# A change to a kernel

A Trainium2 kernel in raw Bass. Each change is traced through the code before it is run; then its result is given, and at the end why.

## The inputs

From the reference program:

~~~python
D_MODEL = 1024
BATCH = 1
SEQ = 512
DEPTH = 1
CONV_WIDTH = D_MODEL // 2
CONV_KERNEL = 31
N_HEADS = 8
HEAD_DIM = 64
ATT_WIDTH = N_HEADS * HEAD_DIM
N_BRANCH = 2
D_FF = -(-8 * D_MODEL // (3 * 256)) * 256
IN_COLS = 2 * CONV_WIDTH + 3 * ATT_WIDTH + N_BRANCH * D_MODEL
Q_BLOCK = 128
EPS = 1e-6
RET_HEADS = 8
RET_HEAD_DIM = 64
RET_WIDTH = RET_HEADS * RET_HEAD_DIM
RET_CHUNK = 128
MLA_HEADS = 8
MLA_NOPE_DIM = 64
MLA_ROPE_DIM = 32
MLA_V_DIM = 64
MLA_Q_RANK = 256
MLA_KV_RANK = 128
MLA_WIDTH = MLA_HEADS * MLA_V_DIM
MIX_WIDTH = RET_WIDTH + MLA_WIDTH
IN_WIDTH = 4 * RET_WIDTH + MLA_Q_RANK + MLA_KV_RANK + MLA_ROPE_DIM
D_FF_2 = 2816
CONV_WIDTH_2 = 3
ROPE_BASE = 10000.0
_drawn_inputs = setup_inputs
def setup_inputs(seed=0):
    out = dict(first_inputs(seed))
    for name, value in second_inputs(seed + 1).items():
        if name != "x":
            out[name + "_2"] = value
    return out
def setup_inputs(seed=0):
    import zlib
    import numpy as np
    out = dict(_drawn_inputs(seed))
    spreads = {}
    factors = {'pre_mix_g': 3.869,
     'post_mix_g': 3.693,
     'pre_ffn_g': 3.872,
     'post_ffn_g': 5.016,
     'conv_b': 4.258,
     'conv_ln_g': 6.907,
     'conv_ln_b': 7.653,
     'attn_norm_w_2': 3.933,
     'ret_gn_w_2': 8.0,
     'mla_q_norm_w_2': 8.0,
     'mla_kv_norm_w_2': 8.0,
     'ffn_norm_w_2': 13.995,
     'conv_b_2': 27.351,
     'final_norm_w_2': 8.355}
    for name, (base, spread) in spreads.items():
        noise = np.random.default_rng([zlib.crc32(name.encode()), seed]).standard_normal(out[name].shape)
        drawn = base * np.exp(spread * noise) if base else spread * noise
        out[name] = __import__('jax').numpy.asarray(drawn.astype(out[name].dtype))
    for name, factor in factors.items():
        out[name] = (out[name] * factor).astype(out[name].dtype)
    return out
~~~

## The kernel

This version passes the check below. Parts that the changes do not touch are left out, as marked.

~~~python
from contextlib import ExitStack
import numpy as np
import concourse.bass as bass
from concourse import mybir
F32 = mybir.dt.float32
F32R = mybir.dt.float32r
I32 = mybir.dt.int32
ACT = mybir.ActivationFunctionType
ALU = mybir.AluOpType
AX = mybir.AxisListType
P = 128
S = 512
D = 1024
DC = D // P
FF = 2816
FC = FF // P
HEADS = 8
PAIRS = HEADS // 2
HD = 64
QB = S // P
EPS = 1e-6
MLA_SCALE = (64 + 32) ** -0.5
NEG = -1e30
TAPS = 32
PAD = TAPS - 1
STAGES = [
    ("glu", 4, 8), ("qk", 4, 8), ("val", 2, 8), ("gate", 8, 8),
    ("att_out", 4, 4), ("conv_out", 4, 4), ("mix_out", 4, 8),
    ("ffn_in0", 8, 8), ("ffn_out0", 4, 8), ("ffn_in1", 8, 8), ("ffn_out1", 4, 8), ("ffn_in2", 6, 8), ("ffn_out2", 4, 6),
    ("ret_qk", 4, 8), ("ret_val", 2, 8), ("latent", 2, 8), ("ret_gate", 2, 8),
    ("up_v", 2, 1), ("up_q", 4, 2), ("up_k", 2, 1), ("mix_out2", 4, 8),
    ("up0", 8, 8), ("down0", 4, 8), ("up1", 8, 8), ("down1", 4, 8), ("up2", 6, 8), ("down2", 4, 6),
]
FFN_PARTS = [8, 8, 6]
# ... lines 35 to 42 stand in the diff
           ("ffn_norm_w_2", DC), ("conv_w_2", 3 * 2 * FC), ("conv_b_2", 2 * FC), ("final_norm_w_2", DC)]
VEC, N_VEC = {}, 0
for _name, _n in VECTORS:
    VEC[_name] = N_VEC
    N_VEC += _n
MATS = ["ident", "tri", "ones_neg", "mask_kq", "mask_qk", "ones", "block_mean"]
SMALL = {"eps": 0, "freq_ret": 1, "sign_ret": 2, "freq_mla": 3, "sign_mla": 4, "log_gamma": 5}
N_SMALL = 16
BLOCK_AT = [0, 512, 1024, 896]
BLOCK_W = [S - kb * P for kb in range(QB)]
ZW = 1280
ROW_AT = [896, 1024, 512, 0]
ROW_W = [(t + 1) * P for t in range(QB)]
HALVES = [(0, 512), (512, ZW)]
NORMS = {}
_q = 0
for _e, (_name, _n) in enumerate([("pre_mix", 8), ("conv_ln", 4), ("post_mix", 8), ("pre_ffn", 8), ("post_ffn", 8),
                                  ("attn2", 8), ("c_kv", 1), ("c_q", 2), ("ffn2", 8), ("final", 8)]):
    NORMS[_name] = (_e, _q, _n)
    _q += _n
ADDED_NORMS = ["pre_mix", "conv_ln", "post_mix", "post_ffn", "ffn2", "final"]
MADE = {"pre_mix": 0, "conv": 8, "pre_ffn": 12, "attn2": 20, "lat": 28, "gn": 31, "ffn2": 35}
MAGIC = 1.5 * 2.0 ** 23
TWO_PI = [6.28125, float(np.float32(0.0019350051879882812)), 2 * np.pi - 6.28125 - float(np.float32(0.0019350051879882812))]
# ... lines 67 to 79 left out
def positive(v):
    return not isinstance(v, int) or v > 0
def build(nc, dram, out):
    st = plan()
    off = [16512]
    def fixed(name, shape, dt=F32):
        size = int(np.prod(shape[1:])) * 4
        t = nc.alloc_sbuf_tensor_at(name, shape, dt, offset=off[0])
        off[0] += (size + 31) // 32 * 32
        return t
    x = fixed("x", [P, DC, S])
    h_hi, h_lo = (fixed(f"h_{p}", [P, DC, S], F32R) for p in ("hi", "lo"))
    raw = [fixed(f"raw{s}", [P, 8, 256]) for s in range(2)]
    w_hi = [fixed(f"w_hi{s}", [P, 8, 256], F32R) for s in range(2)]
    w_lo = [fixed(f"w_lo{s}", [P, 8, 256], F32R) for s in range(2)]
    vec, small = fixed("vec", [P, N_VEC]), fixed("small", [P, N_SMALL])
    mod, gain, c_act = fixed("mod", [P, 6 * DC]), fixed("gain", [P, 4, DC]), fixed("c_act", [P, DC])
    spare = fixed("spare", [P, 2])
    row_stat = fixed("row_stat", [P, 2, 16])
    rounded = fixed("rounded", [P, 5, P], F32R)
    ident, ones, block_mean = fixed("ident", [P, P]), fixed("ones", [P, P]), fixed("block_mean", [P, P])
    ident_r, tri_r, ones_neg_r, mask_kq_r, mask_qk_r = (rounded[:, k, :] for k in range(5))
    BASE = off[0]
    ROOM = 229344 - BASE
    def at(name, kb, shape, dt=F32):
        size = int(np.prod(shape[1:])) * 4
# ... lines 106 to 112 stand in the diff
    ada_acc = [at(f"ada_acc_{s}", 29 + s / 2, [P, P]) for s in range(2)]
    conv_tmp = at("conv_tmp", 30, [P, S])
    gates = at("gates", 32, [P, 2 * DC, S])
    u = at("u", 64, [P, 4, PAD + S])
    conv3 = at("conv3", 72.5, [P, S])
    stage_hi = at("stage_hi", 74.5, [P, 3, S], F32R)
    stage_lo = at("stage_lo", 80.5, [P, 3, S], F32R)
    t_hi, t_lo = at("t_hi", 86.5, [P, ZW], F32R), at("t_lo", 91.5, [P, ZW], F32R)
    ada_raw = [at(f"ada_raw{s}", 96.5 + 4 * s, [P, 8, P]) for s in range(2)]
    glu_sig = [at(f"glu_sig{s}", 92.5 + 2 * s, [P, S]) for s in range(2)]
    sq = [at(f"sq{s}", 74.5 + 2 * s, [P, S]) for s in range(2)]
    sq_sum = at("sq_sum", 78.5, [P, S])
    rs = at("rs", 80.5, [P, S])
    t_n = [at(f"t_n{s}", 82.5 + 2 * s, [P, S]) for s in range(2)]
    h_f = [at(f"h_f{s}", 86.5 + 2 * s, [P, S]) for s in range(2)]
    mean, ln_ms = at("mean", 90.5, [P, S]), at("ln_ms", 92.5, [P, S])
    mid_hi, mid_lo = at("mid_hi", 0, [P, DC, S], F32R), at("mid_lo", 16, [P, DC, S], F32R)
    y = at("y", 32, [P, DC, S])
    act_a = [at(f"act_a{s}", 48 + 2 * s, [P, S]) for s in range(2)]
    act_b = [at(f"act_b{s}", 52 + 2 * s, [P, S]) for s in range(2)]
    act_p = [at(f"act_p{s}", 56 + 2 * s, [P, S]) for s in range(2)]
    cos_ret, sin_ret, cos_mla, sin_mla = (at(n, 61 + 2 * k, [P, S]) for k, n in
                                          enumerate(["cos_ret", "sin_ret", "cos_mla", "sin_mla"]))
# ... lines 136 to 153 left out
    names = """in_const in_mats in_round in_vec in_x0 in_x1 in_lag in_pos ada_f0 ada_f1 ada_f2 ada_f3 ada_f4 ada_f5 ada_f6 ada_f7 ada_a0 ada_a1 raw_full0 raw_full1
        rounded c_act ada0_prod ada0_tree shift0_sum ada0_step scale0_sum mod0_cols mod0_done gain_first pads gain_done
        w_hi_done w_lo_done tile_done group_free
# ... lines 157 to 168 left out
    with ExitStack() as ctx:
        sem = {n: ctx.enter_context(nc.semaphore(n)) for n in names}
        psum = ctx.enter_context(nc.psum_tensor("psum", [P, 8 * S], F32))
        bank = [psum[:, b * S:(b + 1) * S] for b in range(8)]
# ... lines 173 to 176 left out
        raw_full = [sem["raw_full0"], sem["raw_full1"]]
        ada_full = [sem["ada_a0"], sem["ada_a1"]]
        block = ctx.enter_context(nc.Block())
        def col(name, k=0, n=1):
            return vec[:, bass.ds(VEC[name] + k, n)]
        def scol(name, k=0):
            return small[:, bass.ds(SMALL[name] + k, 1)]
        def rstds(name):
            return NORMS[name][0] + (PAIRS if name in ("ffn2", "final") else 0)
        def chunk(t, k, rows=slice(0, P)):
            return t[rows, bass.ds(k, 1), :].rearrange("p a n -> p (a n)")
        def pair_v(t):
            return t.rearrange("p (b n) -> p b n", b=QB)
        @block.sync
        def _(sp):
            sp.dma_start(small[:, :], dram["small"]).then_inc(sem["in_const"], 16)
            sp.dma_start(vec[:, :], dram["vec"]).then_inc(sem["in_vec"], 16)
            def load(stage, k, slot):
                g = stage.g0 + k
                if positive(g - 1):
                    sp.wait_ge(sem["w_lo_done"], g - 1)
                sp.dma_start(raw[slot][:, 0:stage.kc, :].rearrange("p k n -> p (k n)"),
                             dram["w_" + stage.name][bass.ds(k, 1)].rearrange("g p n -> p (g n)")).then_inc(raw_full[slot], 16)
# ... lines 200 to 207 stand in the diff
                def body(i):
                    for s in range(2):
                        load(stage, 2 * i + s, s)
                        for r in range(per):
                            load_ada(ada + (2 * i + s) * per + r, r if per > 1 else s)
                with sp.Fori(0, stage.n // 2) as i:
                    body(i)
            def load_first(*chunks):
                for c in chunks:
                    for half in range(2):
                        sp.dma_start(ada_first[:, 2 * c + half], dram["ada"][half * DC + c]).then_inc(sem[f"ada_f{c}"], 16)
            for t, k in ((ident, 0), (ones, 5), (block_mean, 6)):
                sp.dma_start(t[:, :], dram["mats"][:, k, :]).then_inc(sem["in_mats"], 16)
            load_first(0, 1, 2, 3)
            for half in range(2):
                part = slice(half * DC // 2, (half + 1) * DC // 2)
                sp.dma_start(x[:, part, :], dram["x"][:, part, :]).then_inc(sem[f"in_x{half}"], 16)
# ... lines 225 to 232 stand in the diff
                load(st["glu"], k, k % 2)
                load_ada(k, k % 2)
            stage_loads(st["qk"], 4, 2)
            stage_loads(st["val"], 12, 2)
            stage_loads(st["gate"], 16, 2)
            stage_loads(st["att_out"])
            stage_loads(st["conv_out"])
            stage_loads(st["mix_out"])
            stage_loads(st["ffn_in0"])
            sp.wait_ge(sem["made_lo"], MADE["attn2"])
            sp.dma_start(pos_i[:, :], dram["positions"].to_broadcast([P, S])).then_inc(sem["in_pos"], 16)
            for name in ["ffn_out0", "ffn_in1", "ffn_out1", "ffn_in2", "ffn_out2"]:
                stage_loads(st[name])
            sp.wait_ge(sem["mid_lo_done"], 8 + FC)
            sp.dma_start(lag[:, :], dram["lag"]).then_inc(sem["in_lag"], 16)
            for name in ["ret_qk", "ret_val", "latent", "ret_gate", "up_v", "up_q", "up_k", "mix_out2",
                         "up0", "down0", "up1", "down1", "up2", "down2"]:
                stage_loads(st[name])
            for k in range(DC):
                sp.wait_ge(sem["fin_done"], k + 1)
                sp.dma_start(out[:, k], y[:, k]).then_inc(sem["out_done"], 16)
            sp.wait_ge(sem["out_done"], 16 * DC)
        @block.tensor
        def _(pe):
# ... lines 257 to 272 left out
            def tile(stage, slot, t, x_hi, x_lo, k0=0, rows=False, ready=None, passes=range(PASSES)):
                ps, kc = bank[2 * slot + t], stage.kc
                for r in range(2 if rows else 1):
                    for n in passes:
                        w, xv = ((w_hi, x_hi), (w_lo, x_hi), (w_hi, x_lo))[n]
# ... lines 278 to 289 left out
            def first_group(stage, x_hi, x_lo, k0, ready):
                for k in range(stage.kc):
                    if k >= ready[2]:
                        pe.wait_ge(sem[ready[0]], ready[1] + k - ready[2] + 1)
                    for t in range(2):
                        for n, (w, xv) in enumerate(((w_hi, x_hi), (w_lo, x_hi), (w_hi, x_lo))):
# ... lines 296 to 299 left out
            def weights(g):
                pe.wait_ge(sem["w_lo_done"], g + 1)
# ... lines 302 to 318 left out
                if ready:
                    group(begin, 0, True)
                    group(begin, 1)
                    begin += 1
                if begin < end:
                    with pe.Fori(begin, end) as i:
                        group(i, 0)
                        group(i, 1)
            def scores(zz, q_rows, k_rows, q_at, k_at, hi, lo, start_mask):
                for kb in range(QB):
                    a, w = BLOCK_AT[kb], BLOCK_W[kb]
                    for n, (kk, qq) in enumerate(((hi, hi), (hi, lo), (lo, hi))):
                        last = mm(zz[:, a:a + w], kk[k_rows, k_at, kb * P:(kb + 1) * P], qq[q_rows, q_at, kb * P:S],
                                  start=(n == 0 and kb < 3), stop=(n == 2), skip_group_check=True)
                    if start_mask:
                        last = mm(zz[:, a:a + P], ident_r, mask_kq_r, start=False, stop=True, skip_group_check=True)
                return last
            def values(o, vs_hi, vs_lo, v_at, p_hi, p_lo):
                for kb in range(QB):
                    a, w = BLOCK_AT[kb], BLOCK_W[kb]
                    for n, (vv, aa) in enumerate(((vs_hi, p_hi), (vs_hi, p_lo), (vs_lo, p_hi))):
                        last = mm(o[:, kb * P:S], vv[:, v_at, kb * P:(kb + 1) * P], aa[:, a:a + w],
                                  start=(n == 0 and kb == 0), stop=(n == 2 and kb == QB - 1), skip_group_check=True)
# ... lines 342 to 349 stand in the diff
                if c in SCALE_SUMS:
                    pe.wait_ge(sem["scale0_sum"], SCALE_SUMS.index(c) + 1)
                if c in SHIFT_SUMS:
                    pe.wait_ge(sem["shift0_sum"], SHIFT_SUMS.index(c) + 1)
                for at_col, tile_at, parts in ((DC + c, 2 * c + 1, 2 if c in SCALE_SUMS else DC), (c, 2 * c, 1 if c in SHIFT_SUMS else DC)):
                    for k in range(parts):
                        last = mm(mod_ps[:, at_col:at_col + 1], ada_first[:, tile_at, k, :], c_act[:, k:k + 1] if parts == DC else ones[:, 0:1],
                                  start=(k == 0), stop=(k == parts - 1))
                last.then_inc(sem["mod0_cols"], 1)
            def first_products(g, k):
                if k == 0:
                    weights(g)
                if g == 0:
                    pe.wait_ge(sem["made_lo"], MADE["pre_mix"] + k + 1)
                for t in range(2):
                    for n, (w, xv) in enumerate(((w_hi, h_hi), (w_lo, h_hi), (w_hi, h_lo))):
                        last = mm(bank[2 * g + t], w[g][:, k, t * P:(t + 1) * P], xv[:, k, :],
                                  start=(n == 0 and k == 0), stop=(n == 2 and k == DC - 1))
                    if k == DC - 1:
                        last.then_inc(sem["tile_done"], 1)
            for c in range(4):
                first_columns(c)
            stat_sum("pre_mix")
            first_products(0, 0)
            first_columns(4)
            for k in range(1, 4):
                first_products(0, k)
            first_columns(5)
            first_products(0, 4)
            first_products(1, 0)
            first_columns(6)
            first_products(1, 1)
            first_products(0, 5)
            first_products(1, 2)
            first_columns(7)
            first_products(1, 3)
            first_products(0, 6)
# ... lines 387 to 393 stand in the diff
            gemm(st["qk"], h_hi, h_lo, ada=4, per=2)
            gemm(st["val"], h_hi, h_lo, rows=True, ada=12, per=2)
            def head(i, s):
                rows, n = slice(HD * s, HD * s + HD), 2 * i + s
                for r in range(2):
                    mod_column(16 + n * 2 + r, r)
                if s == 0:
                    pe.wait_ge(sem["qk_lo"], 2 * i + 2)
                scores(z, rows, rows, 0, 1, stage_hi, stage_lo, True).then_inc(sem["z_done"], 1)
                weights(st["gate"].g0 + n)
                tile(st["gate"], s, 0, h_hi, h_lo)
                tile(st["gate"], s, 1, h_hi, h_lo, passes=range(1))
                pe.wait_ge(sem["spl_done"], 2 * n + 2)
                for kb in range(QB):
                    a, w = BLOCK_AT[kb], BLOCK_W[kb]
                    for part in (t_hi, t_lo):
                        last = mm(z[:, a:a + w], tri_r, part[:, a:a + w], start=False, stop=True, skip_group_check=True)
                        for later in range(kb + 1, QB):
                            a2, w2 = BLOCK_AT[later], BLOCK_W[later]
                            last = mm(z[:, a + w - w2:a + w], ones_neg_r, part[:, a2:a2 + w2], start=False, stop=True,
                                      skip_group_check=True)
                last.then_inc(sem["cum_done"], 1)
                tile(st["gate"], s, 1, h_hi, h_lo, passes=range(1, PASSES))
# ... lines 417 to 529 left out
        def _(act):
# ... lines 531 to 535 left out
            def split_hi(stage, k, slot, half):
                g = stage.g0 + k
                act.wait_ge(raw_full[slot], 16 * (stage.g0 // 2 + half + 1))
                if positive(g - 1):
                    act.wait_ge(sem["tile_done"], 2 * g - 2)
                A(w_hi[slot][:, 0:stage.kc, :], raw[slot][:, 0:stage.kc, :], ACT.Copy).then_inc(sem["w_hi_done"], 1)
            def run(stage, evac):
                def step(i, s, final=False):
                    def ahead():
                        if not (final and s):
                            split_hi(stage, 2 * i + s + 1, 1 - s, i + s)
                        elif stage.next:
                            split_hi(stage.next, 0, 0, 0)
# ... lines 549 to 554 left out
                elif n > 2:
# ... lines 556 to 591 left out
                if func is not None:
                    if m >= 2:
                        act.wait_ge(sem["made_lo"], m - 1)
                    A(h_f[m % 2][:, :], src[:, :], func, bias=shift).then_inc(sem["hf_done"], 1)
                    hf[0] += 1
                    act.wait_ge(sem["hf_done"], hf[0])
                    src, shift = h_f[m % 2], None
                if shift is None:
                    A(dst, src[:, :], ACT.Copy).then_inc(sem["made_hi"], 1)
                else:
                    A(dst, src[:, :], ACT.Identity, bias=shift).then_inc(sem["made_hi"], 1)
            act.wait_ge(sem["in_vec"], 16)
            A(c_act[:, :], col("c", 0, DC), ACT.Silu).then_inc(sem["c_act"], 1)
            act.wait_ge(sem["c_act"], 1)
            def first_products(c):
                act.wait_ge(sem[f"ada_f{c}"], 32)
                for k in range(DC):
                    part = ada_first[:, 2 * c, k, :]
                    last = A(part, part, ACT.Copy, scale=c_act[:, k:k + 1])
                last.then_inc(sem["ada0_prod"], 1)
            nc.scalar.preload_act_table_set("natural_log_exp_and_others")
            for c in SHIFT_SUMS[:3]:
                first_products(c)
# ... lines 615 to 623 stand in the diff
                if c == 5:
                    split_hi(st["glu"], 1, 1, 0)
                act.wait_ge(sem["mod0_done"], c + 1)
                made(MADE["pre_mix"] + c, h_hi[:, c, :], mod[:, c:c + 1])
            act.wait_ge(sem["in_round"], 16)
            A(rounded[:, :, :], const_raw[:, :, :], ACT.Copy).then_inc(sem["rounded"], 1)
            def glu(i, s, k, ahead):
                if k == 0:
                    split_hi(st["glu"], 2, 0, 1)
                elif k > 1:
                    ahead()
                arrived(st["glu"], k, 1)
                if positive(k - 1):
                    act.wait_ge(sem["group_free"], k - 1)
                A(glu_sig[s][:, :], bank[2 * s + 1], ACT.Sigmoid).then_inc(sem["sig_done"], 1)
            def qk(i, s, k, ahead):
                ahead()
                arrived(st["qk"], k, 0)
                A(qkT[:, 2 * k, :], bank[2 * s], ACT.Copy)
                arrived(st["qk"], k, 1)
                free(st["qk"], k, lambda: A(qkT[:, 2 * k + 1, :], bank[2 * s + 1], ACT.Copy))
            def rows_of(stage, dst):
                def evac(i, s, k, ahead):
                    ahead()
                    cols = slice(256 * k, 256 * k + 256)
                    arrived(stage, k, 0)
                    A(dst[:, 0:2, cols], bank[2 * s].rearrange("p (b n) -> p b n", b=2), ACT.Copy)
                    arrived(stage, k, 1)
                    free(stage, k, lambda: A(dst[:, 2:4, cols], bank[2 * s + 1].rearrange("p (b n) -> p b n", b=2), ACT.Copy))
                return evac
            run(st["glu"], glu)
# ... lines 655 to 698 left out
            def att_out(i, s, k, ahead):
# ... lines 700 to 704 left out
                elif k == 1:
                    squares("conv_ln", lambda c: (u[:, c, PAD:PAD + S], conv_tmp[:, :], conv3[:, :])[max(0, c - 1)],
                            lambda c: act.wait_ge(sem["xc_done"], c + 1))
                elif k == 2:
                    norm_rstd("conv_ln", 4 * P)
                else:
                    for c in range(4):
                        made(MADE["conv"] + c, h_hi[:, c, :], col("conv_ln_b", c), ACT.Silu)
# ... lines 713 to 749 left out
            for c in range(DC):
                made(MADE["pre_ffn"] + c, h_hi[:, c, :], mod[:, 3 * DC + c:3 * DC + c + 1])
# ... lines 752 to 787 left out
            def ret_pair(stage, i0, beside):
                def evac(_, slot, k, ahead):
                    i = i0 + k
                    for s in range(2):
# ... lines 792 to 796 left out
                        elif i < PAIRS - 1:
# ... lines 798 to 919 left out
            def conv_gated(stage, part):
                def evac(i, s, k, ahead):
# ... lines 922 to 925 left out
                    for t, buf in ((0, act_a[s]), (1, act_b[s])):
                        arrived(stage, k, t)
                        A(buf[:, :], bank[2 * s + t], ACT.Identity, scale=col("conv_w_2", 2 * 2 * FC + t * FC + chan),
                          bias=col("conv_b_2", t * FC + chan)).then_inc(sem["ident_done"], 1)
# ... lines 930 to 941 left out
        def _(dve):
            tt, ts, stt = nc.vector.tensor_tensor, nc.vector.tensor_scalar, nc.vector.scalar_tensor_tensor
            taps = [0]
            def less(out_lo, full, high):
                return tt(out_lo, full, high.bitcast(F32), ALU.subtract)
            def split_lo(stage, k, slot):
                dve.wait_ge(sem["w_hi_done"], stage.g0 + k + 1)
                less(w_lo[slot][:, 0:stage.kc, :], raw[slot][:, 0:stage.kc, :], w_hi[slot][:, 0:stage.kc, :]
                     ).then_inc(sem["w_lo_done"], 1)
            def run(stage, evac):
                def step(i, s, final=False):
                    def ahead():
                        if not (final and s):
                            split_lo(stage, 2 * i + s + 1, 1 - s)
                        elif stage.next:
                            split_lo(stage.next, 0, 0)
# ... lines 958 to 963 left out
                elif n > 2:
# ... lines 965 to 977 left out
            def normalised(m, src, g):
                stt(t_n[m % 2][:, :], src, g, rs[:, :], ALU.mult, ALU.mult).then_inc(sem["tn_done"], 1)
            def made(m0, n, src, g, dst_hi, dst_lo, shift=None, silu=False, before=None):
                for c in range(n + 1):
                    if c < n:
                        if before:
                            before(c)
                        if c >= 2:
                            dve.wait_ge(sem["made_lo"], m0 + c - 1)
                        normalised(m0 + c, src(c), g(c))
                    if c:
                        m = m0 + c - 1
                        dve.wait_ge(sem["made_hi"], m + 1)
                        full = (h_f if silu else t_n)[m % 2]
                        if shift:
                            last = stt(dst_lo[:, c - 1, :], full[:, :], shift(c - 1), dst_hi[:, c - 1, :].bitcast(F32), ALU.add, ALU.subtract)
                        else:
                            last = less(dst_lo[:, c - 1, :], full[:, :], dst_hi[:, c - 1, :])
                        last.then_inc(sem["made_lo"], 1)
            nc.vector.memset(u[:, :, 0:PAD], 0.0).then_inc(sem["pads"], 1)
            dve.wait_ge(sem["in_vec"], 16)
            dve.wait_ge(sem["c_act"], 1)
            def scale_sums(c):
                dve.wait_ge(sem[f"ada_f{c}"], 32)
                for k in range(DC):
                    part, acc = ada_first[:, 2 * c + 1, k, :], ada_first[:, 2 * c + 1, k % 2, :]
                    if k < 2:
                        last = ts(acc, part, c_act[:, k:k + 1], None, ALU.mult)
                    else:
                        dve.wait_ge(sem["ada0_step"], 7 * SCALE_SUMS.index(c) + k - 1)
                        last = stt(acc, part, c_act[:, k:k + 1], acc, ALU.mult, ALU.add)
                    last.then_inc(sem["ada0_step" if k < DC - 1 else "scale0_sum"], 1)
            def modulate(c):
                both = lambda t: t.rearrange("p (h c) -> p c h", h=2)[:, c, :]
                dve.wait_ge(sem["mod0_cols"], c + 1)
                tt(both(mod[:, 0:2 * DC]), both(mod_ps[:, 0:2 * DC]), both(col("ada_b", 0, 2 * DC)), ALU.add).then_inc(sem["mod0_done"], 1)
                dve.wait_ge(sem["mod0_done"], c + 1)
                stt(gain[:, 0, c:c + 1], mod[:, DC + c:DC + c + 1], 1.0, col("pre_mix_g", c), ALU.add, ALU.mult).then_inc(sem["gain_first"], 1)
# ... lines 1016 to 1042 stand in the diff
                if k == 0:
                    split_lo(st["glu"], 2, 0)
                elif k > 1:
                    ahead()
                dve.wait_ge(sem["sig_done"], k + 1)
                arrived(st["glu"], k, 0)
                free(st["glu"], k, lambda: tt(u[:, k, PAD:PAD + S], glu_sig[s][:, :], bank[2 * s], ALU.mult))
            sums = [conv_tmp, conv3]
            def conv_start(pair):
                for a in range(2):
                    c = 2 * pair + a
                    if taps[0] > a:
                        dve.wait_ge(sem["tap"], taps[0] - 1 + a)
                    ts(sums[a][:, :], u[:, c, 0:S], col("conv_w", c * TAPS), col("conv_b", c), ALU.mult, ALU.add).then_inc(sem["tap"], 1)
                taps[0] += 2
            def conv_tap(pair, j, before, last=False):
                for a in range(2):
                    c = 2 * pair + a
                    dve.wait_ge(sem["tap"], before - 1 + a)
                    stt(u[:, c, PAD:PAD + S] if last else sums[a][:, :], u[:, c, bass.ds(j, S)], col("conv_w", c * TAPS + j),
                        sums[a][:, :], ALU.mult, ALU.add).then_inc(sem["tap"], 1)
            def conv_beside(first):
                def evac(i, s, k, ahead):
                    ahead()
# ... lines 1067 to 1073 left out
            run(st["glu"], glu)
# ... lines 1075 to 1078 left out
            def stage_qk(i, before, q, k):
                dve.wait_ge(sem["qk_hi"], 2 * before + 2 * i + 1)
                stt(stage_lo[:, 0, :], chunk(q, i), HD ** -0.5, stage_hi[:, 0, :].bitcast(F32), ALU.mult, ALU.subtract
# ... lines 1082 to 1119 left out
            for c in range(4):
                tt(convolved(c), convolved(c), mean[:, :], ALU.subtract).then_inc(sem["xc_done"], 1)
            def gate_att(i, s, k, ahead):
                if k < 3:
                    ahead()
                else:
                    dve.wait_ge(sem["xc_done"], 4)
                    dve.wait_ge(sem["rs_done"], 2)
                    made(MADE["conv"], 4, convolved, lambda c: col("conv_ln_g", c), h_hi, h_lo, silu=True)
# ... lines 1129 to 1131 left out
                tt(gates[:, DC + 2 * k, :], gates[:, DC + 2 * k, :], bank[2 * s], ALU.mult)
                arrived(st["att_out"], k, 1)
                free(st["att_out"], k, lambda: tt(gates[:, DC + 2 * k + 1, :], gates[:, DC + 2 * k + 1, :], bank[2 * s + 1], ALU.mult))
            run(st["att_out"], gate_att)
            dve.wait_ge(sem["mod_cols"], ADA_REST)
            tt(mod[:, 2 * DC:], mod_ps[:, 2 * DC:], col("ada_b", 2 * DC, 4 * DC), ALU.add).then_inc(sem["mod_done"], 1)
            dve.wait_ge(sem["mod_done"], 1)
            tt(gain[:, 1, :], mod[:, 2 * DC:3 * DC], col("post_mix_g", 0, DC), ALU.mult).then_inc(sem["gain_done"], 1)
            stt(gain[:, 2, :], mod[:, 4 * DC:5 * DC], 1.0, col("pre_ffn_g", 0, DC), ALU.add, ALU.mult).then_inc(sem["gain_done"], 1)
            tt(gain[:, 3, :], mod[:, 5 * DC:6 * DC], col("post_ffn_g", 0, DC), ALU.mult).then_inc(sem["gain_done"], 1)
            def merged(i, s, k, ahead):
                ahead()
                dve.wait_ge(sem["gate_sig"], 2)
                for t in range(2):
                    n = 2 * k + t
                    arrived(st["conv_out"], k, t)
                    gate = lambda: tt(gates[:, n, :], gates[:, n, :], bank[2 * s + t], ALU.mult)
# ... lines 1149 to 1154 left out
                    tt(gates[:, n, :], gates[:, n, :], gates[:, DC + n, :], ALU.add).then_inc(sem["mid_f"], 1)
# ... lines 1156 to 1159 left out
            def add_normed(first, g):
                for c in range(DC + 1):
                    if c < DC:
                        if c >= 2:
                            dve.wait_ge(sem["x_odd" if c % 2 else "x_even"], first // 2 + c // 2)
                        stt(t_n[c % 2][:, :], y[:, c, :], gain[:, g, c:c + 1], rs[:, :], ALU.mult, ALU.mult).then_inc(sem["upd_step"], 1)
                    if c % 2:
                        dve.wait_ge(sem["upd_step"], first + c)
                        tt(x[:, c - 1, :], x[:, c - 1, :], t_n[0][:, :], ALU.add).then_inc(sem["x_even"], 1)
# ... lines 1169 to 1176 left out
            made(MADE["pre_ffn"], DC, lambda c: x[:, c, :], lambda c: gain[:, 2, c:c + 1], h_hi, h_lo,
                 lambda c: mod[:, 3 * DC + c:3 * DC + c + 1])
# ... lines 1179 to 1181 left out
            def gated(stage, part):
                def evac(i, s, k, ahead):
# ... lines 1184 to 1186 left out
                    free(stage, k, lambda: tt(act_p[s][:, :], act_a[s][:, :], bank[2 * s + 1], ALU.mult))
                    mid_low(DC + PART_AT[part] + k, k, s)
                return evac
            def add_to(dst, stage):
                def evac(i, s, k, ahead):
                    ahead()
                    arrived(stage, k, 0)
                    tt(dst[:, 2 * k, :], dst[:, 2 * k, :], bank[2 * s], ALU.add)
                    arrived(stage, k, 1)
                    free(stage, k, lambda: tt(dst[:, 2 * k + 1, :], dst[:, 2 * k + 1, :], bank[2 * s + 1], ALU.add))
# ... lines 1197 to 1203 left out
            made(MADE["attn2"], DC, lambda c: x[:, c, :], lambda c: col("attn_norm_w_2", c), h_hi, h_lo)
            def rotary(i, s, k, ahead):
                ahead()
                for t in range(2):
# ... lines 1208 to 1210 left out
                    elif n == 0:
                        dve.wait_ge(sem["trig"], 4)
                    dve.wait_ge(sem["sw_done"], n + 1)
                    turn = lambda: tt(rope_t[t][:, :], bank[2 * s + t], cos_ret[:, :], ALU.mult)
# ... lines 1215 to 1218 left out
                    tt(swapped[t][:, :], swapped[t][:, :], sin_ret[:, :], ALU.mult).then_inc(sem["rope_s"], 1)
# ... lines 1220 to 1224 left out
                    tt(rqk[:, n, :], rope_t[t][:, :], swapped[t][:, :], ALU.add).then_inc(sem["rp_done"], 1)
# ... lines 1226 to 1228 left out
            def key_rope():
                ps = bank[2 * 1 + 1]
                arrived(st["latent"], 1, 1)
                tt(rope_t[0][64:96, :], ps[64:96, :], cos_mla[64:96, :], ALU.mult).then_inc(sem["rope_m"], 1)
                dve.wait_ge(sem["lat_done"], 2)
                free(st["latent"], 1, lambda: tt(rope_t[1][64:96, :], ps[96:128, :], sin_mla[96:128, :], ALU.mult))
                freed(st["latent"], 1)
                dve.wait_ge(sem["rope_m"], PAIRS + 1)
                tt(kpe[64:96, :], rope_t[0][64:96, :], rope_t[1][64:96, :], ALU.add).then_inc(sem["kpe_done"], 1)
            def ret_pair(i0):
                def evac(_, slot, k, ahead):
                    i = i0 + k
                    for s in range(2):
# ... lines 1242 to 1246 left out
                        for kb in range(QB):
                            a, w = BLOCK_AT[kb], BLOCK_W[kb]
                            last = tt(rp[:, a:a + w], z[:, a:a + w], decay[n % 4][:, 0:w], ALU.mult)
# ... lines 1250 to 1256 left out
                        elif i < PAIRS - 1:
# ... lines 1258 to 1266 left out
            made(MADE["lat"], 1, lambda c: lat[:, 2, :], lambda c: col("mla_kv_norm_w_2"), lat_hi[:, 2:3], lat_lo[:, 2:3])
            dve.wait_ge(sem["rs_done"], 8)
            dve.wait_ge(sem["made_lo"], MADE["lat"] + 1)
            made(MADE["lat"] + 1, 2, lambda c: lat[:, c, :], lambda c: col("mla_q_norm_w_2", c), lat_hi, lat_lo)
            run(st["up_v"], only_ahead)
            dve.wait_ge(sem["ro_evac"], HEADS)
            def rotate(k):
                c, s = PAIRS - 1 - k, k % 2
                for t in range(2):
# ... lines 1276 to 1279 left out
                    tt(rope_t[0][64:96, :], bank[2 * s + t][64:96, :], cos_mla[64:96, :], ALU.mult).then_inc(sem["rope_m"], 1)
                    turn = lambda: tt(rope_t[1][64:96, :], bank[2 * s + t][96:128, :], sin_mla[96:128, :], ALU.mult)
# ... lines 1282 to 1288 left out
                    tt(mq[64:96, 2 * c + t, :], rope_t[0][64:96, :], rope_t[1][64:96, :], ALU.add).then_inc(sem["qrope_done"], 1)
            def queries(i, s, k, ahead):
                m, c = MADE["gn"] + k, PAIRS - 1 - k
                dve.wait_ge(sem["gn_mean"], k + 1)
                tt(rqk[:, c, :], rqk[:, c, :], o_ps, ALU.subtract).then_inc(sem["gn_xc"], 1)
# ... lines 1294 to 1298 left out
                normalised(m, rqk[:, c, :], col("ret_gn_w_2", c))
                dve.wait_ge(sem["tn_done"], m + 1)
                tt(h_f[m % 2][:, :], t_n[m % 2][:, :], rgate[:, c, :], ALU.mult).then_inc(sem["gn_y"], 1)
# ... lines 1302 to 1316 left out
            def mla_max(i, s):
# ... lines 1318 to 1324 left out
                ts(row_stat[:, s, 4:8], row_stat[:, s, 0:4], -MLA_SCALE, None, ALU.mult).then_inc(sem["nmx_done"], 1)
            def mla_norm(i, s):
# ... lines 1327 to 1330 left out
                for t in range(QB):
                    a, w = ROW_AT[t], ROW_W[t]
                    last = ts(mp[s][:, a:a + w], mp[s][:, a:a + w], row_stat[:, s, 12 + t:13 + t], None, ALU.mult)
# ... lines 1334 to 1365 left out
            made(MADE["ffn2"], DC, lambda c: x[:, c, :], lambda c: col("ffn_norm_w_2", c), h_hi, h_lo)
            def conv_gated(stage, part):
                def evac(i, s, k, ahead):
                    c0 = PART_AT[part] + k
                    ahead()
                    for t, buf in ((0, act_a[s]), (1, act_b[s])):
                        tap = lambda back: stt(buf[:, back:], bank[2 * s + t][:, 0:S - back],
                                               col("conv_w_2", ((2 - back) * 2 + t) * FC + c0), buf[:, back:], ALU.mult, ALU.add)
# ... lines 1374 to 1382 left out
                    tt(act_p[s][:, :], act_a[s][:, :], act_b[s][:, :], ALU.mult).then_inc(sem["mid_f"], 1)
# ... lines 1384 to 1390 left out
            for k in range(DC):
                stt(y[:, k, :], x[:, k, :], col("final_norm_w_2", k), rs[:, :], ALU.mult, ALU.mult).then_inc(sem["fin_done"], 1)
        @block.gpsimd
        def _(pool):
            tt, ts = nc.gpsimd.tensor_tensor, nc.gpsimd.tensor_scalar
            def sums(name):
                e, q0, n = NORMS[name]
                for q in range(q0, q0 + n):
                    pool.wait_ge(sem["sq_done"], q + 1)
                    if q == q0:
                        if e:
                            pool.wait_ge(sem["stat_done"], ADDED_NORMS.index(name))
                        last = nc.gpsimd.tensor_copy(sq_sum[:, :], sq[q % 2][:, :])
                    else:
                        pool.wait_ge(sem["sum_done"], q)
                        last = tt(sq_sum[:, :], sq_sum[:, :], sq[q % 2][:, :], ALU.add)
                    last.then_inc(sem["sum_done"], 1)
            def ada_tile(a, slot, half):
                r = ada_raw[slot]
                pool.wait_ge(ada_full[slot], 16 * (half + 1))
                tt(r[:, :, :], r[:, :, :], c_act[:, :].unsqueeze(2).to_broadcast([P, 8, P]), ALU.mult).then_inc(sem["ada_step"], 1)
                for k, n in enumerate((4, 2, 1)):
                    pool.wait_ge(sem["ada_step"], 3 * a + k + 1)
                    if n > 1:
                        tt(r[:, 0:n], r[:, 0:n], r[:, n:2 * n], ALU.add).then_inc(sem["ada_step"], 1)
# ... lines 1416 to 1436 stand in the diff
                ada_tile(2 * i, 0, i)
                ada_tile(2 * i + 1, 1, i)
            for name in ["conv_ln", "post_mix"]:
                sums(name)
            def add_odd(first):
                for c in range(1, DC, 2):
                    pool.wait_ge(sem["upd_step"], first + c + 1)
                    tt(x[:, c, :], x[:, c, :], t_n[1][:, :], ALU.add).then_inc(sem["x_odd"], 1)
            add_odd(0)
            steps = [0]
            def step(ins):
                ins.then_inc(sem["ang_step"], 1)
                steps[0] += 1
                pool.wait_ge(sem["ang_step"], steps[0])
            pool.wait_ge(sem["in_pos"], 16)
            step(nc.gpsimd.tensor_copy(pos_f[:, :], pos_i[:, :]))
            for kind, sin_t, cos_t in (("ret", sin_ret, cos_ret), ("mla", sin_mla, cos_mla)):
                step(ts(angle[:, :], pos_f[:, :], scol("freq_" + kind), None, ALU.mult))
                step(ts(turns[:, :], angle[:, :], 1 / (2 * np.pi), MAGIC, ALU.mult, ALU.add))
                step(ts(turns[:, :], turns[:, :], MAGIC, None, ALU.subtract))
                for part in TWO_PI:
                    step(ts(sin_t[:, :], turns[:, :], part, None, ALU.mult))
                    step(tt(angle[:, :], angle[:, :], sin_t[:, :], ALU.subtract))
                step(ts(angle[:, :], angle[:, :], PI, -PI, ALU.min, ALU.max))
                ts(sin_t[:, :], angle[:, :], scol("sign_" + kind), None, ALU.mult).then_inc(sem["ang_arg"], 1)
                step(ts(turns[:, :], angle[:, :], 0.0, None, ALU.max))
                step(ts(angle[:, :], angle[:, :], 0.0, None, ALU.min))
                step(tt(turns[:, :], turns[:, :], angle[:, :], ALU.subtract))
                ts(cos_t[:, :], turns[:, :], -1.0, float(np.float32(np.pi / 2)), ALU.mult, ALU.add).then_inc(sem["ang_arg"], 1)
# ... lines 1466 to 1488 left out
def stage_weights(a):
# ... lines 1490 to 1495 left out
    out = {"glu": halves(w_in[:, 0:1024], 512, 0, 4), "qk": w_in[:, 1024:2048], "val": w_in[:, 2048:2560], "gate": w_in[:, 2560:],
# ... lines 1497 to 1528 left out
~~~

## The check

Each version is built for the chip and then run in the instruction-level simulator with its race detector on. The run must end, and the outputs must be finite and agree with the reference within bounds. A version can fail by a data race, a semaphore race, a deadlock, NaN or inf, wrong values, a read of memory that it has not written, or a refusal by the build. The simulator fills memory that was never written with NaN and refuses most reads of bytes that still belong to an earlier tile.

## Change 1, to the kernel above

~~~diff
--- before.py
+++ after.py
@@ -35,8 +35,8 @@
 PART_AT = [0, 8, 16]
 ADA_FIRST = 16
 ADA_REST = 6 * DC - ADA_FIRST
-SCALE_SUMS = [0, 1, 3, 4, 5, 6, 7]
-SHIFT_SUMS = [0, 1, 3, 4, 5, 6]
+SCALE_SUMS = [1, 2, 3, 4, 5, 6, 7]
+SHIFT_SUMS = [1, 2, 3, 4, 5, 6]
 VECTORS = [("c", DC), ("ada_b", 6 * DC), ("pre_mix_g", DC), ("post_mix_g", DC), ("pre_ffn_g", DC), ("post_ffn_g", DC),
            ("conv_w", 4 * TAPS), ("conv_b", 4), ("conv_ln_g", 4), ("conv_ln_b", 4),
            ("attn_norm_w_2", DC), ("ret_gn_w_2", PAIRS), ("mla_q_norm_w_2", 2), ("mla_kv_norm_w_2", 1),
@@ -106,7 +106,7 @@
         assert kb * 1024 + size <= ROOM, (name, kb, size, ROOM)
         return nc.alloc_sbuf_tensor_at(name, shape, dt, offset=BASE + int(kb * 1024))
     ada_first = at("ada_first", 0, [P, ADA_FIRST, 8, P])
-    const_raw = at("const_raw", 96.5, [P, 5, P])
+    const_raw = at("const_raw", 86.5, [P, 5, P])
     qkT = at("qkT", 0, [P, 2 * PAIRS, S])
     v_rows = at("v_rows", 16, [P, QB, S])
     zbuf = at("zbuf", 24, [P, ZW])
@@ -200,8 +200,6 @@
             def load_ada(a, slot):
                 if positive(a - 1):
                     sp.wait_ge(sem["ada_sum"], a - 1)
-                if isinstance(a, int) and a == 0:
-                    sp.wait_ge(sem["rounded"], 1)
                 sp.dma_start(ada_raw[slot][:, :, :].rearrange("p k n -> p (k n)"),
                              dram["ada"][bass.ds(ADA_FIRST + a, 1)].rearrange("g p k n -> p (g k n)")).then_inc(ada_full[slot], 16)
             def stage_loads(stage, ada=None, per=0):
@@ -225,8 +223,8 @@
             load(st["glu"], 0, 0)
             load_first(4, 5)
             load(st["glu"], 1, 1)
+            load_first(6, 7)
             sp.dma_start(const_raw[:, :, :], dram["mats"][:, 0:5, :]).then_inc(sem["in_round"], 16)
-            load_first(6, 7)
             for s in range(2):
                 load_ada(s, s)
             for k in range(2, st["glu"].n):
@@ -342,8 +340,6 @@
                 return last
             pe.wait_ge(sem["in_mats"], 48)
             def first_columns(c):
-                if c:
-                    pe.wait_ge(sem["mod0_done"], c)
                 if c not in SCALE_SUMS or c not in SHIFT_SUMS:
                     pe.wait_ge(sem[f"ada_f{c}"], 32)
                     pe.wait_ge(sem["c_act"], 1)
@@ -387,7 +383,6 @@
             first_products(0, 7)
             for k in range(4, DC):
                 first_products(1, k)
-            pe.wait_ge(sem["mod0_done"], DC)
             for a in range(2):
                 mod_column(a, a)
             gemm(st["glu"], h_hi, h_lo, ada=0, per=1, steps=(1, 2))
@@ -615,9 +610,9 @@
             for half in range(2):
                 act.wait_ge(sem[f"in_x{half}"], 16)
                 squares("pre_mix", lambda c: x[:, c, :], lambda c: None, range(half * DC // 2, (half + 1) * DC // 2))
+            split_hi(st["glu"], 0, 0, 0)
             act.wait_ge(sem["in_const"], 16)
             norm_rstd("pre_mix", D, load=False)
-            split_hi(st["glu"], 0, 0, 0)
             for c in range(DC):
                 if c in (2, 4, 6):
                     first_products(SHIFT_SUMS[2 + c // 2])
@@ -1016,27 +1011,26 @@
                 dve.wait_ge(sem["gain_first"], c + 1)
             def ahead_of(c):
                 if c == 0:
+                    split_lo(st["glu"], 0, 0)
                     dve.wait_ge(sem["rs_done"], 1)
-                if c >= 3:
-                    if c == 3:
-                        scale_sums(4)
-                    else:
-                        if c > 4:
-                            scale_sums(c)
-                        modulate(c)
-            scale_sums(0)
-            scale_sums(1)
-            modulate(0)
-            modulate(1)
-            scale_sums(3)
-            modulate(2)
+                elif c == 3:
+                    scale_sums(4)
+                elif c > 3:
+                    if c > 4:
+                        scale_sums(c)
+                    modulate(c)
+                    if c == 5:
+                        split_lo(st["glu"], 1, 1)
+            for c in range(1, 4):
+                scale_sums(c)
             for c in range(1, DC):
                 dve.wait_ge(sem["sq_done"], c + 1)
                 if c > 1:
                     dve.wait_ge(sem["sum_done"], c)
                 tt(sq_sum[:, :], sq[0][:, :] if c == 1 else sq_sum[:, :], sq[c % 2][:, :], ALU.add
                    ).then_inc(sem["sum_done"], 2 if c == 1 else 1)
-            modulate(3)
+            for c in range(4):
+                modulate(c)
             made(MADE["pre_mix"], DC, lambda c: x[:, c, :], lambda c: gain[:, 0, c:c + 1], h_hi, h_lo, lambda c: mod[:, c:c + 1],
                  before=ahead_of)
             def glu(i, s, k, ahead):
@@ -1416,21 +1410,14 @@
                 if positive(a - 1):
                     pool.wait_ge(sem["mod_cols"], a - 1)
                 tt(ada_acc[slot][:, :], r[:, 0, :], r[:, 1, :], ALU.add).then_inc(sem["ada_sum"], 1)
-            def first_low(k):
-                pool.wait_ge(sem["w_hi_done"], k + 1)
-                tt(w_lo[k][:, :, :], raw[k][:, :, :], w_hi[k][:, :, :].bitcast(F32), ALU.subtract).then_inc(sem["w_lo_done"], 1)
             for a, c in enumerate(SHIFT_SUMS):
                 r = ada_first[:, 2 * c]
-                if c == 4:
-                    first_low(0)
                 pool.wait_ge(sem["ada0_prod"], a + 1)
                 for j, n in enumerate((4, 2, 1)):
                     if j:
                         pool.wait_ge(sem["ada0_tree"], 2 * a + j)
                     tt(r[:, 0:n], r[:, 0:n], r[:, n:2 * n], ALU.add).then_inc(sem["ada0_tree" if n > 1 else "shift0_sum"], 1)
-                if c == 5:
-                    first_low(1)
-            pool.wait_ge(sem["mod0_cols"], DC)
+            pool.wait_ge(sem["mod0_cols"], 4)
             ada_tile(0, 0, 0)
             ada_tile(1, 1, 0)
             with pool.Fori(1, ADA_REST // 2) as i:
~~~

### Trace

1. The diff, in order.
   - `SCALE_SUMS` becomes [1..7] and `SHIFT_SUMS` becomes [1..6]. Chunk 2 joins the sums and chunk 0 leaves them.
   - `const_raw` moves from 96.5 to 86.5 KiB.
   - `load_ada` loses its wait on `rounded`.
   - The `const_raw` DMA moves behind `load_first(6, 7)`.
   - `first_columns` loses `pe.wait_ge(sem["mod0_done"], c)`, and PE loses the wait for `DC` before `mod_column`.
   - ACT's `split_hi(glu,0)` moves ahead of `norm_rstd`.
   - DVE takes over both first `split_lo` calls, and `modulate(0..3)` moves behind the square sums.
   - Pool loses `first_low`, and its wait falls from `mod0_cols` 8 to 4.

2. Index order of the sums.
   - DVE calls `scale_sums` for 1, 2, 3, then 4 at c=3, then 5, 6, 7. That matches the indices 0..6, so `7 * index + k - 1` keeps counting: 1..6 for chunk 1, 8..13 for chunk 2.
   - ACT issues products for 1, 2, 3, then `SHIFT_SUMS[2 + c//2]` gives 4, 5, 6 at c=2, 4, 6. Pool's loop has the same order.
   - Does PE read chunk 0 raw? It is in neither list, so PE waits `ada_f0` and `c_act` and contracts eight parts with `c_act`. No engine alters tiles 0 and 1. Chunk 7's shift still goes directly, behind `ada_f7`. The values are right.

3. `const_raw` is 5*128*4 = 2560 bytes, at 86.5 to 89. It shares bytes with `h_f0`, `h_f1` and `t_hi`.
   - Could one of them be written before ACT reads `const_raw`? In pre_mix, `made` has `func` None, so `h_f` is untouched; `t_n` ends at 86.5 and `ada_first` ends at 64.
   - ACT waits `in_round` and rounds before its glu run. The uses of `h_f` and `t_hi` belong to the later attention and convolution stages. DVE's glu waits `sig_done`, which ACT posts after the rounding.
   - `ada_raw` at 96.5 no longer overlaps `const_raw`, so the dropped `rounded` wait has nothing left to protect. Closed.

4. Pool's earlier `ada_tile` writes `ada_acc` at 29 and 29.5 KiB. Each ada_first tile is 4 KiB, so this is tile 7, the scale tile of chunk 3.
   - PE's fourth `mod0_cols` increment follows its reads of tile 7, and PE waited `scale0_sum` 3, so DVE's writes are behind it as well. The wait for 4 covers both.

5. Low weight halves.
   - `split_lo(glu,0)` needs `w_hi_done` 1; ACT posts it after the squares, which need only x and the square sums. It needs `raw_full0`, whose load has no wait.
   - `split_lo(glu,1)` at c=5 needs `w_hi_done` 2. ACT reaches c=5 after `made(4)`, which needs `mod0_done` 5 and t_n 4, both issued by DVE at c=4.
   - `w_lo_done` is now incremented by DVE alone. The load for k=2 waits on 1 and finds it.

6. Is there a cycle?
   - DVE at c=4 waits `mod0_cols` 5; PE's `first_columns(4)` follows `first_products(0,0)`, which needs `made_lo` 1, posted at c=1, and `scale0_sum` 4, posted at c=3.
   - DVE at c=5 waits 6; PE needs `made_lo` 4, posted at c=4, and shift sum 5 from ACT's c=4.
   - At c=6, PE needs `w_lo_done` 2, `made_lo` 5 and shift sum 6, whose product ACT issues at c=6 after `made(5)`. At c=7, PE needs `made_lo` 6.
   - Before `rs_done`, PE's columns 0..3 need sums that DVE, ACT and Pool issue without it. No cycle.

7. The removed `mod0_done` waits. `mod_ps` columns c and 8+c lie within 48 fp32 columns, hence one 2 KiB bank if it starts on a bank boundary (its line is left out). The Trainium skill's PSUM page says a TensorE write and a VectorE read in one bank and quadrant at once are an error even at disjoint columns.
   - c=4: PE has waited `made_lo` 1, posted after `modulate(0..3)`. Ordered.
   - c=5: `made_lo` 4 is posted after `modulate(4)` in the same DVE iteration. Ordered.
   - c=6: `made_lo` 5 is behind `modulate(5)`. c=7: `made_lo` 6 is behind `modulate(6)`. `mod_column` follows `first_products(0,6)`, whose `made_lo` 7 is behind `modulate(7)`. All ordered.

8. Chunks 0 to 3. PE runs `for c in range(4): first_columns(c)` with no wait on DVE's reads. DVE runs `modulate(0)` behind `mod0_cols` 1 alone. May it read columns 0 and 8 while PE writes 1..3 or 9..11?
   - DVE's position follows eight `sq_done` from ACT. ACT has issued product 3 before them, but PE's chunk 3 also waits Pool's tree, `shift0_sum` 3. Nothing DVE waits for before `modulate(0)` depends on that tree or on PE beyond count 1.
   - So PE's writes for chunks 1..3 and DVE's reads for 0..2 have no edge in either direction. Formerly `first_columns(1)` waited `mod0_done` 1, and so on.
   - By time, the overlap is unlikely: the squares need x, loaded behind the first ada tiles, while Pool's tree and a few one-column matmuls are short. A detector that goes by semaphore order at bank grain reports it; one that looks at bytes or actual overlap does not.

9. Numbers: each `start` clears bits in the whole bank, but the previous column's group has ended, and its data stay. No wrong sum arises from dropping the waits.

10. Forecast. Indices, memory moves, weights and waiting chains close. The one open place is the unordered pair of PE writes to `mod_ps` for chunks 1..3 and DVE `modulate(0..2)` reads in the same bank. It is certain as a missing edge but improbable as an overlap in time. A bank conflict is the likeliest first failure, with a pass close behind.

Verdict before the run: it fails with a data race (chance of passing: 46 in 100).

### Result

The version failed with a data race.

~~~text
PsumBankConflict: PSUM bank conflict (core 0): DVE READ(psum) and the earlier PE WRITE(psum) both use PSUM bank 6, partitions 0-31, and nothing orders them: the earlier instruction is PE instruction #25 and engine DVE is only synchronized with PE instructions through #16.
Prior Instruction I-938 :  PE Matmult out=[dt.float32@psum_set+3331:[[4096, 128], [1, 1]]] in=[dt.float32@ones_67_set:[[128, 128], [1, 1]], dt.float32@ada_first_69_set+6144:[[16384, 128], [1, 128]]] start_tensor_calc=True stop_tensor_calc=True tile_size=(128, 128) tile_position=(0, 0)  update:S[mod0_cols]++1
Current Instruction I-7918 : DVE TensorTensor wait:S[mod0_cols]>=1 out=[dt.float32@mod_60_set:[[48, 128], [8, 2]]] in=[dt.float32@psum_set+3328:[[4096, 128], [8, 2]], dt.float32@vec_58_set+8:[[435, 128], [8, 2]]] op=AluOpType.add  update:S[mod0_done]++1
~~~

## Trying a fix

Step 8's missing edge: PE instruction #25 writes chunk 3's shift column, 3331, in bank 6, while I-7918, `modulate(0)`, waits only `mod0_cols` >= 1, through #16. All four columns must precede the first read; waiting in `modulate` needs no PE round trips.

~~~diff
--- before.py
+++ after.py
@@ -1005,5 +1005,5 @@
             def modulate(c):
                 both = lambda t: t.rearrange("p (h c) -> p c h", h=2)[:, c, :]
-                dve.wait_ge(sem["mod0_cols"], c + 1)
+                dve.wait_ge(sem["mod0_cols"], max(c + 1, 4))
                 tt(both(mod[:, 0:2 * DC]), both(mod_ps[:, 0:2 * DC]), both(col("ada_b", 0, 2 * DC)), ALU.add).then_inc(sem["mod0_done"], 1)
                 dve.wait_ge(sem["mod0_done"], c + 1)
~~~

A count of 4 puts every early column write before `modulate(0)`; later columns already follow `made_lo`. The new wait needs scale sums issued before it and shift products that ACT issues before the squares, so no cycle appears. A fault hidden behind this one, most likely at the moved `const_raw` or in left-out `stat_sum` lines, remains possible but unlikely. Chance of passing: 88 in 100.

The patched version passed the check.

The run confirms that the edge was the failure and that the longer wait makes no deadlock; the patched version was not run on a chip. The patch cures the fault. It gives up reading the first columns before chunk 3's have been written. "All four columns must precede the first read" is too strong: restoring `pe.wait_ge(sem["mod0_done"], c)` for chunks 1 to 3 would order them too, each write after the previous read.

## Why change 1 failed

The rule comes from the message: two engines on one PSUM bank and quadrant need an ordering, even at disjoint columns. Before the change, `pe.wait_ge(sem["mod0_done"], c)` made PE hold each chunk's columns until DVE had read the previous ones.

A run on a chip could go wrong: the Trainium skill's PSUM page gives `PSUM_COLLISION` and wrong read data for a TensorE write that overlaps a VectorE read in one bank and quadrant. Whether the two overlap in time here was not run.

The trace in hindsight. The forecast was right. Step 8 decided it. The result also settles two doubts left open: the columns lie in one bank, and the checker goes by ordering at bank grain.

Step 1's "`modulate(0..3)` moves behind the square sums" is false: `modulate(3)` already stood after that loop, so only 0 to 2 moved.

Step 8's "no edge in either direction" for writes 1..3 against reads 0..2 is too wide, and step 10 repeats it. `modulate(1)` waits for 2 and `modulate(2)` for 3, so write 1 precedes both and write 2 precedes the latter. Six of the nine pairs are open. The patched version orders all nine.

Step 8's "By time, the overlap is unlikely" was a guess, not run. Step 7 rested on the left-out line that places `mod_ps`.

To carry over. When a change drops a wait that made TensorE hold its next write until VectorE had read the same PSUM bank, check that each remaining read is ordered, before or after, against every TensorE write to that bank and quadrant, not just against the writes of the columns it reads.
